# A change to a kernel

A Trainium2 kernel in Tile. Each change is traced through the code before it is run; then its result is given, and at the end why.

## The inputs

From the reference program:

~~~python
D_MODEL = 1024
BATCH = 1
SEQ = 256
DEPTH = 2
D_MIX = D_MODEL
D_A = D_MIX // 4
H_A = 4
HD_A = D_A // H_A
CHUNK = 128
D_B = D_MIX // 2
H_B = 4
DH_B = D_B // (2 * H_B)
D_C = D_MIX // 4
G_C = 4
GD_C = D_C // G_C
POOL_WINDOWS = (2, 4, 8, 16)
D_IN = 2 * D_A + 3 * D_B + D_C
Q_BLOCK = 128
NUM_BUCKETS = 32
MAX_EXACT = NUM_BUCKETS // 2
MAX_DISTANCE = 128
D_FF = 2816
N_EXPERTS = 8
TOP_K = 2
D_FF_EXPERT = 3584
N_DENSE = (DEPTH + 1) // 2
N_MOE = DEPTH // 2
ALPHA = (2 * DEPTH) ** 0.25
BETA = (8 * DEPTH) ** -0.25
EPS = 1e-5
kernel_name = "hybrid_gmlp_diffattn_pool_moe_deepnorm"
F32 = jnp.float32
_drawn_inputs = setup_inputs
def setup_inputs(seed: int = 0) -> dict:
    key = jax.random.key(seed)
    ks = jax.random.split(key, 24)
    nrm = lambda k, shape, sc: jax.random.normal(k, shape, F32) * sc
    return {
        "x": nrm(ks[0], (BATCH, SEQ, D_MODEL), 1.0),
        "w_in": nrm(ks[1], (DEPTH, D_MODEL, D_IN), D_MODEL ** -0.5),
        "w_out": nrm(ks[2], (DEPTH, D_MIX, D_MODEL), BETA * D_MIX ** -0.5),
        "gmlp_ws": nrm(ks[3], (DEPTH, H_A, CHUNK, CHUNK), CHUNK ** -0.5),
        "gmlp_bs": 1.0 + nrm(ks[4], (DEPTH, H_A, CHUNK), 0.02),
        "lam_q1": nrm(ks[5], (DEPTH, DH_B), 0.1),
        "lam_k1": nrm(ks[6], (DEPTH, DH_B), 0.1),
        "lam_q2": nrm(ks[7], (DEPTH, DH_B), 0.1),
        "lam_k2": nrm(ks[8], (DEPTH, DH_B), 0.1),
        "diff_subln_g": 1.0 + nrm(ks[9], (DEPTH, 2 * DH_B), 0.02),
        "rel_bias": nrm(ks[10], (NUM_BUCKETS, H_B), 0.5),
        "pool_w": nrm(ks[11], (DEPTH, G_C, GD_C, GD_C), GD_C ** -0.5),
        "pool_scale": 1.0 + nrm(ks[12], (DEPTH, D_C), 0.1),
        "ln1_g": 1.0 + nrm(ks[13], (DEPTH, D_MODEL), 0.02),
        "ln1_b": nrm(ks[14], (DEPTH, D_MODEL), 0.02),
        "ln2_g": 1.0 + nrm(ks[15], (DEPTH, D_MODEL), 0.02),
        "ln2_b": nrm(ks[16], (DEPTH, D_MODEL), 0.02),
        "ffn_w1": nrm(ks[17], (N_DENSE, D_MODEL, D_FF), D_MODEL ** -0.5),
        "ffn_w3": nrm(ks[18], (N_DENSE, D_MODEL, D_FF), D_MODEL ** -0.5),
        "ffn_w2": nrm(ks[19], (N_DENSE, D_FF, D_MODEL), BETA * D_FF ** -0.5),
        "router_w": nrm(ks[20], (N_MOE, D_MODEL, N_EXPERTS), D_MODEL ** -0.5),
        "moe_w1": nrm(ks[21], (N_MOE, N_EXPERTS, D_MODEL, D_FF_EXPERT), D_MODEL ** -0.5),
        "moe_w3": nrm(ks[22], (N_MOE, N_EXPERTS, D_MODEL, D_FF_EXPERT), D_MODEL ** -0.5),
        "moe_w2": nrm(ks[23], (N_MOE, N_EXPERTS, D_FF_EXPERT, D_MODEL), BETA * D_FF_EXPERT ** -0.5),
    }
def setup_inputs(seed=0):
    import zlib
    import numpy as np
    out = dict(_drawn_inputs(seed))
    spreads = {}
    factors = {'gmlp_bs': 26.165, 'lam_q1': 2.706, 'diff_subln_g': 7.128, 'pool_scale': 3.912}
    for name, (base, spread) in spreads.items():
        noise = np.random.default_rng([zlib.crc32(name.encode()), seed]).standard_normal(out[name].shape)
        drawn = base * np.exp(spread * noise) if base else spread * noise
        out[name] = __import__('jax').numpy.asarray(drawn.astype(out[name].dtype))
    for name, factor in factors.items():
        out[name] = (out[name] * factor).astype(out[name].dtype)
    return out
~~~

## The kernel

This version passes the check below. Parts that the changes do not touch are left out, as marked.

~~~python
import math
from contextlib import ExitStack
import numpy as np
import concourse.bass as bass
import concourse.tile as tile
from concourse import mybir
from concourse._compat import with_exitstack
from concourse.masks import make_identity
F32 = mybir.dt.float32
F32R = mybir.dt.float32r
I32 = mybir.dt.int32
AF = mybir.ActivationFunctionType
ALU = mybir.AluOpType
AX = mybir.AxisListType
ENG = mybir.EngineType
P = 128
D = 1024
S = 256
KC = D // P
DEPTH = 2
H = 4
D_FF = 2816
NE = 8
FE = 3584
ALPHA = (2 * DEPTH) ** 0.25
EPS = 1e-5
NEG = -1.0e30
WINDOWS = (2, 4, 8, 16)
UW = 1024
# ... lines 30 to 33 left out
def trunk_kernel(ctx: ExitStack, tc: tile.TileContext, x, w_in, w_out, gmlp_ws, gmlp_bs, lam_q1, lam_k1,
                 lam_q2, lam_k2, diff_subln_g, rel_bias, pool_w, pool_scale, ln1_g, ln1_b, ln2_g, ln2_b,
                 ffn_w1, ffn_w3, ffn_w2, router_w, moe_w1, moe_w3, moe_w2, k_misc, k_band, k_hot, out):
    nc = tc.nc
    V, A, G, T = nc.vector, nc.scalar, nc.gpsimd, nc.tensor
    raws = ctx.enter_context(tc.tile_pool(name="raws", bufs=RAW))
    splits = ctx.enter_context(tc.tile_pool(name="splits", bufs=HL))
    keep = ctx.enter_context(tc.tile_pool(name="keep", bufs=1))
    small = ctx.enter_context(tc.tile_pool(name="small", bufs=4))
    dram = ctx.enter_context(tc.tile_pool(name="dram", bufs=1, space=bass.MemoryType.DRAM))
    ps = ctx.enter_context(tc.tile_pool(name="ps", bufs=4, space=bass.MemoryType.PSUM))
    def rot(name="rot"):
        return ps.tile([P, 512], F32, tag="rot", name=name)
    def acc(name="acc"):
        return ps.tile([P, 512], F32, tag="acc", name=name)
    def w2k(name, dt=F32):
        return work[0].tile([P, 512], dt, tag="w2k", name=name)
    def f32(ap):
        return ap.bitcast(F32)
    units = []
    def add_k(w, k0, nk, c0, nco):
# ... lines 55 to 62 stand in the diff
                w1, w3, w2, f0, nf = blk
                for w in (w1, w3):
                    add_k(w, 0, KC, f0, nf)
# ... lines 66 to 72 stand in the diff
            add_k(w_in[l], 0, 8, c0, 256)
        for r in W_OUT_ROWS:
            add_k(w_out[l], r, 2, 0, D)
        add_ffn(ffn_blocks if l % 2 == 0 else moe_blocks)
    state = {"load": 0, "split": 0, "use": 0, "done": 0}
    raw_t, hl_t = {}, {}
    def pump_loads(limit=RAW):
        while state["load"] < len(units) and state["load"] - state["split"] < limit:
            u = state["load"]
            src, a = units[u]
            t = raws.tile([P, UW], F32, tag="raw", name=f"raw{u}")
# ... lines 84 to 86 left out
    def pump(limit=HL):
        pump_loads()
        while state["split"] < len(units) and state["split"] - state["done"] < limit:
            u = state["split"]
            t = raw_t.pop(u)
            hi = splits.tile([P, UW], F32R, tag="hi", name=f"hi{u}")
            lo = splits.tile([P, UW], F32R, tag="lo", name=f"lo{u}")
            A.activation(hi, t, AF.Copy)
            (G if POOL and u % POOL == POOL - 1 else V).tensor_tensor(lo, t, f32(hi), op=ALU.subtract)
            hl_t[u] = (hi, lo)
            state["split"] += 1
            pump_loads()
    def take(n):
        got = []
        for _ in range(n):
            u = state["use"]
            state["use"] += 1
            a = units[u][1]
            got.append(tuple(t.rearrange("p (a b) -> p a b", a=a) for t in hl_t.pop(u)))
        return got
    def done(n):
        state["done"] += n
        pump()
    def passes(us, xh, xl, cols=slice(None)):
        pairs, k0 = [], 0
        for wh, wl in us:
            ks = range(wh.shape[1])
            pairs += [(x_(k0 + k), wh[:, k, cols]) for k in ks for x_ in (xh, xl)]
            pairs += [(xh(k0 + k), wl[:, k, cols]) for k in ks]
            k0 += len(ks)
        return pairs
    def mm(o, pairs, start=True, stop=True):
        for i, (st, mv) in enumerate(pairs):
            T.matmul(o, st, mv, start=start and i == 0, stop=stop and i == len(pairs) - 1)
    def split_to(hi, lo, src):
        A.activation(hi, src, AF.Copy)
        V.tensor_tensor(lo, src, f32(hi), op=ALU.subtract)
    xcur = keep.tile([P, 2, D], F32, name="xcur")
    for tb in range(2):
# ... lines 126 to 142 left out
    prep = pre.enter_context(tc.tile_pool(name="prep", bufs=1))
# ... lines 144 to 157 left out
    band = prep.tile([P, 4, 384], F32, name="band")
    nc.sync.dma_start(out=band, in_=k_band)
    wpool = prep.tile([P, DEPTH, 2, P], F32, name="wpool")
# ... lines 161 to 165 left out
    def bcast(v):
        ts = []
        for i in range(2):
            t = w2k("lnp")
            nc.gpsimd.dma_start(out=t, in_=bass.AP(tensor=v.tensor, offset=v.offset + 512 * i, ap=[[0, P], [1, 512]]))
            ts.append(t)
        return ts
    def xt_tiles(name):
        return (keep.tile([P, KC, S], F32R, tag="xTh", name=name + "h"),
                keep.tile([P, KC, S], F32R, tag="xTl", name=name + "l"))
    def transpose_x(dst, tb, c0, c1, plain=None):
        for c in range(c0, c1, 4):
            pt = rot("pxT")
            for k in range(4):
                T.transpose(pt[:, k * P:(k + 1) * P], xcur[:, tb, (c + k) * P:(c + k + 1) * P], ident)
            v = pt.rearrange("p (k t) -> p k t", k=4)
            sl = slice(tb * P, (tb + 1) * P)
            if plain is not None:
                A.activation(plain[:, c:c + 4, :], v, AF.Copy)
            if dst is not None:
                split_to(dst[0][:, c:c + 4, sl], dst[1][:, c:c + 4, sl], v)
    xT = xt_tiles("xT0")
    transpose_x(xT, 0, 0, 8)
    pump(1)
    transpose_x(xT, 1, 0, 8)
    pump()
    colT = prep.tile([P, 14], F32, name="colT")
    tbias = prep.tile([P, H, 384], F32, name="tbias")
    def parameters():
        pc = rot("pcols")
        T.transpose(pc[:, 0:14], cols, ident[0:14, 0:14])
        V.tensor_copy(colT, pc[:, 0:14])
        rbb = w2k("rbb")[0:33, :].rearrange("p (h t) -> p h t", h=H)
        V.tensor_copy(rbb, rb[:, :, None].to_broadcast([33, H, P]))
        scratch = dram.tile([H, P, 384], F32, name="scratch")
        for h in range(H):
            pr = rot("pR")
            T.matmul(pr[:, 0:384], rbb[:, h, :], hot, start=True, stop=True)
            rr = w2k("rr")
            A.activation(rr[:, 0:384], pr[:, 0:384], AF.Copy)
            nc.gpsimd.dma_start(out=scratch[h], in_=rr[:, 0:384])
            sc = scratch[h]
# ... lines 208 to 227 stand in the diff
            us = take(2)
            pq = rot("p" + nm)
            for hh in range(2):
                mm(pq[:, hh * S:(hh + 1) * S],
                   [(w, d) for d, w in passes(us, lambda k: xh[:, k, :], lambda k: xl[:, k, :],
                                              slice(hh * P, (hh + 1) * P))])
            t = w2k(nm)
            A.activation(t, pq, AF.Copy)
            qkv[nm] = t.rearrange("p (h t) -> p h t", h=2)
            done(2)
# ... lines 238 to 244 stand in the diff
            pS = [acc("pS") for _ in range(2)]
            e = prep.tile([P, 2, 384], F32, tag="e", name="e", bufs=4)
            for qb in range(2):
                nk = P * (qb + 1)
                for m in range(2):
                    sl = slice(m * 64, (m + 1) * 64)
                    T.matmul(pS[m][:, qb * P:qb * P + nk], q[sl, h % 2, qb * P:(qb + 1) * P], k[sl, h % 2, 0:nk],
# ... lines 252 to 280 stand in the diff
                for kb in range(qb + 1):
                    i = qb + kb
                    T.matmul(po[:, h * P:(h + 1) * P], aT[h][:, i * P:(i + 1) * P],
                             vt[h // 2][:, kb * 256 + (h % 2) * P:kb * 256 + (h % 2) * P + P],
# ... lines 285 to 292 stand in the diff
            V.tensor_reduce(ms, sq.rearrange("p (h d) -> p h d", h=H), axis=AX.X, op=ALU.add)
            G.tensor_scalar(ms, ms, 1.0 / P, EPS, op0=ALU.mult, op1=ALU.add)
            G.tensor_tensor(ms, ms, mhalf[:, 0:H], op=ALU.pow)
            V.tensor_tensor(ov, ov, ms[:, :, None].to_broadcast([P, H, P]), op=ALU.mult)
            pt = acc("poT")
            for h in range(H):
                T.transpose(pt[:, h * P:(h + 1) * P], o[:, h * P:(h + 1) * P], ident)
            for q in range(2):
                hi, lo = mix[1 + q]
                pv = pt[:, q * S:(q + 1) * S].rearrange("p (h t) -> p h t", h=2)
                ts = slice(qb * P, (qb + 1) * P)
                A.activation(hi[:, :, ts], pv, AF.Copy, scale=gl)
                V.scalar_tensor_tensor(lo[:, :, ts], pv, gl, f32(hi)[:, :, ts], op0=ALU.mult, op1=ALU.subtract)
# ... lines 306 to 330 stand in the diff
        junk = w2k("junk")[:, 0:64]
        for i in range(2):
            V.scalar_tensor_tensor(junk, lamv[:, 2 * i, l], 1.0, lamv[:, 2 * i + 1, l], op0=ALU.mult, op1=ALU.mult,
                                   accum_out=ssum[:, i:i + 1])
        nlam = small.tile([P, 1], F32, tag="nlam", name="nlam")
        A.activation(ssum, ssum, AF.Exp)
        V.scalar_tensor_tensor(nlam, ssum[:, 1:2], -lami, ssum[:, 0:1], op0=ALU.add, op1=ALU.subtract)
        gl = small.tile([P, 1], F32, tag="gl", name="gl")
        V.tensor_scalar(gl, colT[:, 8 + l:9 + l], 1.0 - lami, None, op0=ALU.mult)
        wsT = prep.tile([P, H, P], F32, tag="wsT", name="wsT")
        wm = ws_l[:, l]
        G.affine_select(out=wm, in_=wm, pattern=[[0, H], [-1, P]], compare_op=ALU.is_ge, fill=0.0, base=0,
                        channel_multiplier=1)
        unit_T("q0")
        pw = acc("pw")
# ... lines 346 to 381 stand in the diff
        v8 = v.rearrange("p (a d) -> p a d", d=64)
        sv = small.tile([P, 8], F32, tag="sv", name="sv")
        V.tensor_reduce(sv, v8, axis=AX.X, op=ALU.add)
        V.tensor_scalar(sv, sv, -1.0 / 64, None, op0=ALU.mult)
        V.tensor_tensor(v8, v8, sv[:, :, None].to_broadcast([P, 8, 64]), op=ALU.add)
        sq = w2k("sqv")
        A.activation(sq, v, AF.Square)
        V.tensor_reduce(sv, sq.rearrange("p (a d) -> p a d", d=64), axis=AX.X, op=ALU.add)
# ... lines 390 to 409 stand in the diff
            T.matmul(pg[:, h * P:(h + 1) * P].rearrange("p (a d) -> p a d", a=2), wsT[:, h, :],
                     v3[:, :, h * 64:(h + 1) * 64], start=True, stop=True)
        ya = w2k("ya")
        for h in range(H):
            V.scalar_tensor_tensor(ya.rearrange("p (a c) -> p a c", a=2)[:, :, h * 64:(h + 1) * 64],
                                   pg[:, h * P:(h + 1) * P].rearrange("p (a d) -> p a d", a=2),
# ... lines 416 to 460 stand in the diff
        pt = rot("pgT")
        for c in range(nf // P):
            T.transpose(pt[:, c * P:(c + 1) * P], g[:, c * P:(c + 1) * P], ident)
        gh, gl_ = w2k("gTh", F32R), w2k("gTl", F32R)
        split_to(gh[:, 0:nf], gl_[:, 0:nf], pt[:, 0:nf])
        return gh, gl_
    def y_mm(accs, gh, gl_, us, first, last):
# ... lines 468 to 474 stand in the diff
        tsl = [slice(tb * P, (tb + 1) * P) for tb in range(2)]
        gs = {}
        for j in range(n):
            nf = ffn_blocks[j][4]
            nu = nf // P
            if j == 0:
                w1, w3 = take(nu), take(nu)
                gs[j] = []
                for tb in range(2):
                    p1, p3 = rot("h1"), rot("h3")
# ... lines 485 to 496 stand in the diff
            for tb in range(2):
                p1 = rot("h1")
                h_mm(p1, xh, xl, tsl[tb], w1, nf)
                s = w2k("s")
                A.activation(s[:, 0:nf], p1[:, 0:nf], AF.Silu)
                ss.append(s)
            done(nu)
            gT = [turn_g(gs[j - 1][tb], ffn_blocks[j - 1][4]) for tb in range(2)]
            w3 = take(nu)
            for tb in range(2):
                p3 = rot("h3")
                h_mm(p3, xh, xl, tsl[tb], w3, nf)
                V.tensor_tensor(ss[tb][:, 0:nf], ss[tb][:, 0:nf], p3[:, 0:nf], op=ALU.mult)
            gs[j] = ss
            done(nu)
            w2 = take(ffn_blocks[j - 1][4] // P)
            if j < n - 1:
                for tb in range(2):
                    y_mm(accs[tb], *gT[tb], w2, j == 1, False)
                done(len(w2))
            else:
# ... lines 518 to 556 stand in the diff
    counts = moe.tile([P, NE], I32, name="counts")
# ... lines 558 to 564 stand in the diff
        V.tensor_copy(lg, pl[:, tb * NE:(tb + 1) * NE])
        lj = lg[:, None, :].to_broadcast([P, NE, NE])
        le = lg[:, :, None].to_broadcast([P, NE, NE])
        c1 = w2k("c1")[:, 0:64].rearrange("p (a b) -> p a b", a=NE)
        c2 = w2k("c2")[:, 0:64].rearrange("p (a b) -> p a b", a=NE)
        V.tensor_tensor(c1, lj, le, op=ALU.is_gt)
        V.tensor_tensor(c2, lj, le, op=ALU.is_equal)
        V.tensor_tensor(c2, c2, tri8, op=ALU.mult)
        V.tensor_tensor(c1, c1, c2, op=ALU.add)
        rank = small.tile([P, NE], F32, tag="rank", name="rank")
        V.tensor_reduce(rank, c1, axis=AX.X, op=ALU.add)
        V.tensor_scalar(sel[:, tb], rank, 2.0, None, op0=ALU.is_lt)
        mx = small.tile([P, 1], F32, tag="mxr", name="mxr")
        V.tensor_reduce(mx, lg, axis=AX.X, op=ALU.max, negate=True)
        A.activation(lg, lg, AF.Exp, bias=mx)
        sm = small.tile([P, 1], F32, tag="smr", name="smr")
        V.scalar_tensor_tensor(lg, lg, 1.0, sel[:, tb], op0=ALU.mult, op1=ALU.mult, accum_out=sm)
        V.reciprocal(sm, sm)
        V.tensor_scalar(gates[:, tb], lg, sm, None, op0=ALU.mult)
    pk = rot("pslot")
    T.matmul(pk[:, 0:NE], upper, sel[:, 0], start=True, stop=True)
    T.matmul(pk[:, NE:2 * NE], ones, sel[:, 0], start=True, stop=False)
    T.matmul(pk[:, NE:2 * NE], upper, sel[:, 1], start=False, stop=True)
    T.matmul(pk[:, 2 * NE:3 * NE], ones, sel[:, 0], start=True, stop=False)
    T.matmul(pk[:, 2 * NE:3 * NE], ones, sel[:, 1], start=False, stop=True)
    V.tensor_copy(counts, pk[:, 2 * NE:3 * NE])
    few = moe.tile([P, 2, NE], F32, name="few")
    V.tensor_scalar(few[:, 0], pk[:, 2 * NE:3 * NE], 64.5, None, op0=ALU.is_lt)
# ... lines 593 to 598 stand in the diff
    warm = small.tile([P, 1], F32, tag="warm", name="warm")
    A.activation(warm, gates[:, 1, 0:1], AF.Silu)
    xgs = [[moe.tile([P, KC, P], F32R, tag=f"xg{q}{i}", name=f"xg{q}{i}") for i in range(4)] for q in range(2)]
    gs = [[moe.tile([P, 512], F32, tag=f"g{q}{i}", name=f"g{q}{i}") for i in range(2)] for q in range(2)]
    hB = [moe.tile([P, 512], F32, tag=f"hB{i}", name=f"hB{i}") for i in range(2)]
    gT = [moe.tile([P, 512], F32R, tag=f"gT{i}", name=f"gT{i}") for i in range(4)]
    yacc = [[acc("py") for _ in range(2)] for _ in range(2)]
    for t in xgs[0] + xgs[1]:
        G.memset(f32(t)[:, 0, 0:1], 0.0)
    for t in gs[0] + gs[1] + hB:
        G.memset(t[:, 0:1], 0.0)
    for t in gT:
        G.memset(f32(t)[:, 0:1], 0.0)
# ... lines 612 to 614 left out
    cnt = [nc.values_load(counts[0:1, e:e + 1], engines=[ENG.PE, ENG.Activation, ENG.DVE], min_val=0, max_val=S,
                          skip_runtime_bounds_check_because=why) for e in range(NE)]
    def evac_gather(xg, i0, phi, plo, c, narrow):
        a, b_ = phi.rearrange("p (k t) -> p k t", k=4), plo.rearrange("p (k t) -> p k t", k=4)
        if narrow:
            A.activation(xg[i0][:, c:c + 4, 0:64], a[:, :, 0:64], AF.Copy)
            A.activation(xg[i0][:, c:c + 4, 64:128], b_[:, :, 64:128], AF.Copy)
        else:
            A.activation(xg[i0][:, c:c + 4, :], a, AF.Copy)
            A.activation(xg[i0 + 1][:, c:c + 4, :], b_, AF.Copy)
    def gather_sel(e):
        iot = w2k("iot")[:, 0:S]
        for b_ in range(2):
            sl = slice(b_ * P, (b_ + 1) * P)
            V.scalar_tensor_tensor(iot[:, sl], fold[:, sl], few[:, b_, e:e + 1], iota[:, sl], op0=ALU.mult, op1=ALU.add)
        se = moe.tile([P, 2, S], F32R, tag="se", name="se")
        for tb in range(2):
            V.tensor_scalar(se[:, tb], iot, slot[:, tb, e:e + 1], None, op0=ALU.is_equal)
        st = moe.tile([P, 2, S], F32R, tag="ste", name="ste", bufs=2)
# ... lines 634 to 639 left out
    def gather(e, se, c):
        xg = xgs[e % 2]
        def block(b_, narrow):
            pair = []
            for i in range(2):
                pgt = rot("pxg")
                for k in range(4):
                    for tb in range(2):
                        T.matmul(pgt[:, k * P:(k + 1) * P], x1[i][:, tb, (c + k) * P:(c + k + 1) * P],
                                 se[:, tb, b_ * P:(b_ + 1) * P], start=(tb == 0), stop=(tb == 1))
                pair.append(pgt)
            evac_gather(xg, 2 * b_, *pair, c, narrow)
        by_count(cnt[e], block)
    def evac_y(accs):
        yh = [w2k("yh", F32R) for _ in range(2)]
        yl = [w2k("yl", F32R) for _ in range(2)]
        for hf in range(2):
            split_to(yh[hf], yl[hf], accs[hf])
        return yh, yl
    def scatter(e, sb, y, st):
        yh, yl = y
        for tb in range(2):
            for hf in range(2):
                po = rot("psc")
                T.matmul(po, st[:, sb, tb * P:(tb + 1) * P], yh[hf], start=True, stop=False)
                T.matmul(po, st[:, sb, tb * P:(tb + 1) * P], yl[hf], start=False, stop=True)
                xs = xcur[:, tb, hf * 512:(hf + 1) * 512]
                V.scalar_tensor_tensor(xs, po, gates[:, tb, e:e + 1], xs, op0=ALU.mult, op1=ALU.add)
# ... lines 668 to 670 left out
        with cond.Else():
            block(0, False)
            with tc.If(n > P):
                with tc.If(n <= 192) as c2:
                    block(1, True)
                with c2.Else():
                    block(1, False)
    nb = FE // 512
    n = NE * nb
    every = slice(0, P)
# ... lines 681 to 686 stand in the diff
        pt = rot("pgT")
        if narrow:
            for k, h in enumerate((g, hB[b_])):
                for c in range(4):
                    T.matmul(pt[:, k * 256 + c * 64:k * 256 + (c + 1) * 64], h[:, c * P:(c + 1) * P], pairs,
                             start=True, stop=True)
            t = w2k("t")[:, 0:256]
            A.activation(t, pt[:, 0:256], AF.Silu)
            V.tensor_tensor(t, t, pt[:, 256:512], op=ALU.mult)
            tv = t.rearrange("p (c t) -> p c t", c=4)
            h3 = hi.rearrange("p (c t) -> p c t", c=4)
            V.tensor_copy(h3[:, :, 0:64], tv)
            V.tensor_tensor(h3[:, :, 64:128], tv, f32(hi).rearrange("p (c t) -> p c t", c=4)[:, :, 0:64], op=ALU.subtract)
        else:
            for c in range(4):
                T.transpose(pt[:, c * P:(c + 1) * P], g[:, c * P:(c + 1) * P], ident)
            split_to(hi, lo, pt)
    def h_block(xg, b_, narrow, us, name):
        ph = rot(name)
        if narrow:
            x0 = xg[2 * b_]
            mm(ph, [(x0[:, 2 * i + k, :], w[:, k, :]) for i in range(4) for w in us[i] for k in range(2)])
        else:
            h_mm(ph, xg[2 * b_], xg[2 * b_ + 1], every, us, 512)
        return ph
    def y_block(accs, j, b_, narrow, us, first, last):
        hi, lo = gT[2 * b_], gT[2 * b_ + 1]
        if narrow:
            for hf in range(2):
                mm(accs[hf], [(hi[:, i * P:(i + 1) * P], w[:, 0, hf * 512:(hf + 1) * 512]) for i in range(4) for w in us[i]],
                   first, last)
        else:
            y_mm(accs, hi, lo, us, first, last)
    ctx.enter_context(tc.manual_schedule())
    y_e = None
    for j in range(n + 1):
        e, i = divmod(j, nb)
        pe, pi = divmod(j - 1, nb)
        if j < n:
            xg = xgs[e % 2]
            us = take(4)
            def h1(b_, narrow):
                ph = h_block(xg, b_, narrow, us, "h1")
# ... lines 730 to 735 left out
            done(4)
        if j < n:
            us = take(4)
            def h3(b_, narrow):
                ph = h_block(xg, b_, narrow, us, "h3")
                if narrow:
                    A.activation(hB[b_], ph, AF.Copy)
                else:
                    d = gs[j % 2][b_]
                    V.tensor_tensor(d, d, ph, op=ALU.mult)
            by_count(cnt[e], h3)
            done(4)
        if j:
            us = take(4)
# ... lines 750 to 757 left out
            by_count(cnt[e], lambda b_, narrow: turn_block(j, b_, narrow))
        if e + 1 < NE:
            if i == 2:
                sel_e[e + 1] = gather_sel(e + 1)
            elif i in (3, 4):
                gather(e + 1, sel_e[e + 1][0], 4 * (i - 3))
        if j:
            done(4)
    scatter(NE - 1, 0, y_e, sel_e[NE - 1][1])
    with tc.If(cnt[NE - 1] > P):
# ... lines 768 to 775 stand in the diff
    misc[:, 0:128] = r[:, None] < r[None, :]
    misc[:, 128:384] = np.arange(256)[None, :]
    misc[:, 384:640] = -64.0 * ((np.arange(256) // 64) % 2)[None, :]
    e = np.arange(NE)
    misc[:, 640:704] = (e[None, :] < e[:, None]).astype(np.float32).reshape(1, 64)
    misc[:, 704:768] = (r[:, None] % 64) == np.arange(64)[None, :]
    band = np.zeros((P, 4, 384), np.float32)
    s, t = np.arange(P)[:, None], np.arange(256)[None, :]
    for g, w in enumerate(WINDOWS):
        cnt = np.minimum(t + 1, w).astype(np.float32)
        inside = (t >= s) & (t - s < w)
        band[:, g, 0:256] = inside * (np.float32(1) / cnt) - (s == t)
        t2 = t[:, 0:128]
        inside = (t2 >= s) & (t2 - s < w)
        band[:, g, 256:384] = inside * np.float32(1.0 / w) - (s == t2)
    dist = 255 - np.arange(384)
    nn = np.maximum(dist, 0)
    nf = np.maximum(nn, 1).astype(np.float32)
    large = 16 + (np.log(nf / np.float32(16)) / np.float32(math.log(128 / 16)) * np.float32(16)).astype(np.int32)
# ... lines 795 to 801 left out
    return {"k_misc": misc, "k_band": band, "k_hot": hot}
_INS = ["x", "w_in", "w_out", "gmlp_ws", "gmlp_bs", "lam_q1", "lam_k1", "lam_q2", "lam_k2", "diff_subln_g", "rel_bias",
        "pool_w", "pool_scale", "ln1_g", "ln1_b", "ln2_g", "ln2_b", "ffn_w1", "ffn_w3", "ffn_w2", "router_w",
        "moe_w1", "moe_w3", "moe_w2"]
_OUTS = [((1, S, D), "float32")]
def kernel(**inputs):
# ... lines 808 to 813 left out
    for name, v in data.items():
        a = np.ascontiguousarray(v)
        arrays[f"in_{name}_dram"] = a
        args.append(nc.dram_tensor(f"in_{name}_dram", a.shape, mybir.dt.from_np(a.dtype), kind="ExternalInput").ap())
    for i, (shape, dtype) in enumerate(_OUTS):
        dt = mybir.dt.from_np(np.dtype(dtype))
        args.append(nc.dram_tensor(f"out_{i}_dram", shape, dt, kind="ExternalOutput").ap())
# ... lines 821 to 824 left out
~~~

## The check

Each version is built for the chip and then run in the instruction-level simulator with its race detector on. The run must end, and the outputs must be finite and agree with the reference within bounds. A version can fail by a data race, a semaphore race, a deadlock, NaN or inf, wrong values, a read of memory that it has not written, or a refusal by the build. The simulator fills memory that was never written with NaN and refuses most reads of bytes that still belong to an earlier tile. Tile gives a tile its slot at its first write; tiles of one tag take their slots in the order in which the code first writes them, while other ready work may be reordered; a deadlock over slots is found when the kernel is built.

## Change 1, to the kernel above

~~~diff
--- before.py
+++ after.py
@@ -55,8 +55,8 @@
         step = UW // nco
         for k in range(k0, k0 + nk, step):
             units.append((w[k * P:(k + step) * P, c0:c0 + nco].rearrange("(c p) f -> p c f", p=P), step))
-    W_IN_COLS = [2048, 1536, 512, 1024, 768, 1280, 256, 0, 1792]
-    W_OUT_ROWS = [6, 0, 2, 4]
+    W_IN_COLS = [1536, 1792, 512, 1024, 768, 1280, 256, 0, 2048]
+    W_OUT_ROWS = [2, 4, 0, 6]
     def add_ffn(blocks):
         for j, blk in enumerate(blocks + [None]):
             if blk is not None:
@@ -66,7 +66,7 @@
             if j:
                 w1, w3, w2, f0, nf = blocks[j - 1]
                 add_k(w2, f0 // P, nf // P, 0, D)
-    ffn_blocks = [(ffn_w1[0], ffn_w3[0], ffn_w2[0], f0, nf) for f0, nf in [(0, 256)] + [(f, 512) for f in range(256, D_FF, 512)]]
+    ffn_blocks = [(ffn_w1[0], ffn_w3[0], ffn_w2[0], f0, nf) for f0, nf in [(0, 512), (512, 512), (1024, 256), (1280, 512), (1792, 512), (2304, 512)]]
     moe_blocks = [(moe_w1[0, e], moe_w3[0, e], moe_w2[0, e], f0, 512) for e in range(NE) for f0 in range(0, FE, 512)]
     for l in range(DEPTH):
         for c0 in W_IN_COLS:
@@ -208,20 +208,33 @@
             for o, c0, c1 in ((255, 0, 128), (127, 128, 384)):
                 nc.gpsimd.dma_start(out=tbias[:, h, c0:c1],
                                     in_=bass.AP(tensor=sc.tensor, offset=sc.offset + o, ap=[[383, P], [1, c1 - c0]]))
-    def layer_norm(tb, g, b):
-        st = small.tile([P, 2, 6], F32, tag="st", name="st")
-        for i in range(2):
-            V.bn_stats(st[:, i, :], xcur[:, tb, i * 512:(i + 1) * 512])
-        mv = small.tile([P, 2], F32, tag="mv", name="mv")
-        V.bn_aggr(mv, st)
+    def residual(tb, hf, acc_, sums):
+        xs = xcur[:, tb, hf * 512:(hf + 1) * 512]
+        V.scalar_tensor_tensor(xs, xs, ALPHA, acc_, op0=ALU.mult, op1=ALU.add, accum_out=sums[:, hf:hf + 1])
+    def layer_norm(tb, sums, g, b, after_half=None):
+        nmu = small.tile([P, 2], F32, tag="nmu", name="nmu")
+        V.tensor_scalar(nmu[:, 1:2], sums[:, 0:1], sums[:, 1:2], -1.0 / (32 * D), op0=ALU.add, op1=ALU.mult)
+        V.tensor_scalar(nmu[:, 0:1], sums[:, 0:1], sums[:, 1:2], -1.0 / D, op0=ALU.add, op1=ALU.mult)
+        sq = small.tile([P, 2], F32, tag="sq", name="sq")
         rs = small.tile([P, 1], F32, tag="rs", name="rs")
-        G.tensor_scalar(rs, mv[:, 1:2], EPS, None, op0=ALU.add)
+        halves = [xcur[:, tb, i * 512:(i + 1) * 512] for i in range(2)]
+        for i, v in enumerate(halves):
+            junk = w2k("junk")
+            A.activation(junk, v, AF.Square, bias=nmu[:, 1:2], scale=1.0 / 32, accum_out=sq[:, i:i + 1])
+        for i, v in enumerate(halves):
+            V.scalar_tensor_tensor(v, v, nmu[:, 0:1], g[i], op0=ALU.add, op1=ALU.mult)
+        G.tensor_scalar(rs, sq[:, 0:1], sq[:, 1:2], EPS, op0=ALU.add, op1=ALU.add)
         G.tensor_tensor(rs, rs, mhalf[:, 0:1], op=ALU.pow)
-        for i in range(2):
-            v = xcur[:, tb, i * 512:(i + 1) * 512]
-            V.scalar_tensor_tensor(v, v, mv[:, 0:1], g[i], op0=ALU.subtract, op1=ALU.mult)
+        for i, v in enumerate(halves):
             V.scalar_tensor_tensor(v, v, rs, b[i], op0=ALU.mult, op1=ALU.add)
-    def mixer(l, xT, after_block):
+            if after_half:
+                after_half(i)
+    def add_norm(tb, accs, g, b):
+        sums = small.tile([P, 2], F32, tag="sums", name="sums")
+        for hf in range(2):
+            residual(tb, hf, accs[hf], sums)
+        layer_norm(tb, sums, g, b)
+    def mixer(l, xT, after_block, turn_0, g, b):
         xh, xl = xT
         qkv = {}
         def unit_T(nm):
@@ -238,7 +251,7 @@
         def unit_N(pv, us, tb):
             sl = slice(tb * P, (tb + 1) * P)
             mm(pv[:, tb * 256:(tb + 1) * 256], passes(us, lambda k: xh[:, k, sl], lambda k: xl[:, k, sl]))
-        r1 = [small.tile([P, H], F32, tag="r1", name="r1") for _ in range(2)]
+        rc = small.tile([P, H, 2, 2], F32, tag="rc", name="rc")
         aT = {}
         def soft(h):
             q, k = qkv[f"q{h // 2}"], qkv[f"k{h // 2}"]
@@ -252,29 +265,29 @@
                              start=True, stop=True)
             for m in range(2):
                 V.scalar_tensor_tensor(e[:, m, :], pS[m][:, 0:384], 0.125, tbias[:, h, :], op0=ALU.mult, op1=ALU.add)
+            evs = [e[:, :, 0:P], e[:, :, P:3 * P]]
+            mx = small.tile([P, 2, 2], F32, tag="mx", name="mx")
+            sm = small.tile([P, 2, 2], F32, tag="sm", name="sm")
             for qb in range(2):
-                nk = P * (qb + 1)
-                ev = e[:, :, qb * P:qb * P + nk]
-                mx = small.tile([P, 2], F32, tag="mx", name="mx")
-                V.tensor_reduce(mx, ev, axis=AX.X, op=ALU.max, negate=True)
-                sm = small.tile([P, 2], F32, tag="sm", name="sm")
+                V.tensor_reduce(mx[:, qb], evs[qb], axis=AX.X, op=ALU.max, negate=True)
                 for m in range(2):
-                    A.activation(ev[:, m, :], ev[:, m, :], AF.Exp, bias=mx[:, m:m + 1], accum_out=sm[:, m:m + 1])
-                rc = small.tile([P, 2], F32, tag="rc", name="rc")
-                V.reciprocal(rc, sm)
-                V.tensor_copy(r1[qb][:, h:h + 1], rc[:, 0:1])
-                cf = small.tile([P, 1], F32, tag="cf", name="cf")
-                V.scalar_tensor_tensor(cf, sm[:, 0:1], nlam, rc[:, 1:2], op0=ALU.mult, op1=ALU.mult)
-                V.scalar_tensor_tensor(ev[:, 0, :], ev[:, 1, :], cf, ev[:, 0, :], op0=ALU.mult, op1=ALU.add)
+                    A.activation(evs[qb][:, m, :], evs[qb][:, m, :], AF.Exp, bias=mx[:, qb, m:m + 1],
+                                 accum_out=sm[:, qb, m:m + 1])
+            V.reciprocal(rc[:, h], sm)
+            cf = small.tile([P, 2], F32, tag="cf", name="cf")
+            V.scalar_tensor_tensor(cf, sm[:, :, 0], nlam, rc[:, h, :, 1], op0=ALU.mult, op1=ALU.mult)
+            for qb in range(2):
+                ev = evs[qb]
+                V.scalar_tensor_tensor(ev[:, 0, :], ev[:, 1, :], cf[:, qb:qb + 1], ev[:, 0, :],
+                                       op0=ALU.mult, op1=ALU.add)
             aT[h] = e
         def turn(h):
             pa = acc("pa")
             for i in range(3):
                 T.transpose(pa[:, i * P:(i + 1) * P], aT[h][:, 0, i * P:(i + 1) * P], ident)
             t = w2k("aT")
-            V.tensor_copy(t[:, 0:384], pa[:, 0:384])
+            A.activation(t[:, 0:384], pa[:, 0:384], AF.Copy)
             aT[h] = t
-        o_n = []
         def attend(qb):
             po = acc("po")
             for h in range(H):
@@ -285,8 +298,8 @@
                              start=(kb == 0), stop=(kb == qb))
             o = w2k("o")
             ov = o.rearrange("p (h d) -> p h d", h=H)
-            V.tensor_tensor(ov, po.rearrange("p (h d) -> p h d", h=H), r1[qb][:, :, None].to_broadcast([P, H, P]),
-                            op=ALU.mult)
+            V.tensor_tensor(ov, po.rearrange("p (h d) -> p h d", h=H),
+                            rc[:, :, qb, 0][:, :, None].to_broadcast([P, H, P]), op=ALU.mult)
             sq = w2k("sq")
             A.activation(sq, o, AF.Square)
             ms = small.tile([P, H], F32, tag="ms", name="ms")
@@ -306,25 +319,22 @@
         def mix_pair():
             return [w2k("mix", F32R).rearrange("p (c t) -> p c t", c=2) for _ in range(2)]
         mix = [None] * 4
-        wc, wv0 = take(2), take(2)
-        pcc, pv = rot("pcc"), rot("pV0")
+        wv = [take(2) for _ in range(2)]
+        pvs = [rot("pV") for _ in range(2)]
         if l == 0:
-            for tb in range(2):
-                unit_N(pcc, wc, tb)
-            for tb in range(2):
-                unit_N(pv, wv0, tb)
+            for q in range(2):
+                for tb in range(2):
+                    unit_N(pvs[q], wv[q], tb)
+            parameters()
         else:
             for tb in range(2):
-                unit_N(pcc, wc, tb)
-                unit_N(pv, wv0, tb)
+                for q in range(2):
+                    unit_N(pvs[q], wv[q], tb)
                 if tb == 0:
                     after_block()
-        if l == 0:
-            parameters()
-        ct, v0 = w2k("ct"), w2k("V0")
-        A.activation(ct, pcc, AF.Copy)
-        A.activation(v0, pv, AF.Copy)
-        vt = [v0]
+        vt = [w2k("V") for _ in range(2)]
+        for q in range(2):
+            A.activation(vt[q], pvs[q], AF.Copy)
         done(4)
         lami = 0.8 - 0.6 * math.exp(-0.3 * l)
         ssum = small.tile([P, 2], F32, tag="lsum", name="lsum")
@@ -346,36 +356,19 @@
         for h in range(H):
             T.transpose(pw[:, h * P:(h + 1) * P], wm[:, h, :], ident)
         A.activation(wsT, pw.rearrange("p (h t) -> p h t", h=H), AF.Copy)
-        pp = acc("pp")
-        for g in range(4):
-            o = (g % 2) * 64
-            q = g // 2
-            T.matmul(pp[o:o + 64, q * S:(q + 1) * S], ct[:, g * 64:(g + 1) * 64], band[:, g, 0:256],
-                     start=True, stop=False)
-            T.matmul(pp[o:o + 64, q * S + P:(q + 1) * S], ct[:, 256 + g * 64:256 + (g + 1) * 64], band[:, g, 256:384],
-                     start=False, stop=True)
-        yc = w2k("yc")
-        A.activation(yc, pp, AF.Copy)
         unit_T("k0")
-        pz = acc("pz")
-        for q in range(2):
-            T.matmul(pz[:, q * S:(q + 1) * S], wpool[:, l, q, :], yc[:, q * S:(q + 1) * S], start=True, stop=True)
-        mix[3] = mix_pair()
-        for q in range(2):
-            scl = colT[:, 10 + 2 * l + q:11 + 2 * l + q]
-            hi, lo = mix[3]
-            A.activation(hi[:, q, :], pz[:, q * S:(q + 1) * S], AF.Copy, scale=scl)
-            V.scalar_tensor_tensor(lo[:, q, :], pz[:, q * S:(q + 1) * S], scl, f32(hi)[:, q, :],
-                                   op0=ALU.mult, op1=ALU.subtract)
+        soft(0)
         unit_T("q1")
-        soft(0)
+        soft(1)
         unit_T("k1")
-        soft(1)
+        soft(2)
         pv = rot("pv")
         w = take(2)
         unit_N(pv, w, 0)
         turn(0)
+        soft(3)
         unit_N(pv, w, 1)
+        turn(1)
         v = w2k("v")
         A.activation(v, pv, AF.Gelu)
         done(2)
@@ -390,20 +383,25 @@
         G.tensor_scalar(sv, sv, 1.0 / 64, EPS, op0=ALU.mult, op1=ALU.add)
         G.tensor_tensor(sv, sv, mhalf, op=ALU.pow)
         V.tensor_tensor(v8, v8, sv[:, :, None].to_broadcast([P, 8, 64]), op=ALU.mult)
-        soft(2)
         pu = rot("pu")
         w = take(2)
         unit_N(pu, w, 0)
-        turn(1)
+        turn(2)
+        turn(3)
+        mix[1], mix[2] = mix_pair(), mix_pair()
+        attend(0)
         unit_N(pu, w, 1)
         u = w2k("u")
         A.activation(u, pu, AF.Gelu)
         done(2)
-        soft(3)
-        pv = rot("pV1")
+        attend(1)
+        pcc = rot("pcc")
         w = take(2)
-        unit_N(pv, w, 0)
-        turn(2)
+        unit_N(pcc, w, 0)
+        unit_N(pcc, w, 1)
+        ct = w2k("ct")
+        A.activation(ct, pcc, AF.Copy)
+        done(2)
         v3 = v.rearrange("p (a c) -> p a c", a=2)
         pg = acc("pg")
         for h in range(H):
@@ -416,45 +414,54 @@
                                    colT[:, l * H + h:l * H + h + 1],
                                    u.rearrange("p (a c) -> p a c", a=2)[:, :, h * 64:(h + 1) * 64],
                                    op0=ALU.add, op1=ALU.mult)
-        unit_N(pv, w, 1)
-        v1 = w2k("V1")
-        A.activation(v1, pv, AF.Copy)
-        vt.append(v1)
+        ws = [take(2) for _ in range(3)]
+        accs = [[rot("ph") for _ in range(2)] for _ in range(2)]
+        def out_rows(tb, i):
+            hi, lo = mix[W_OUT_ROWS[i] // 2]
+            sl = slice(tb * P, (tb + 1) * P)
+            for hf in range(2):
+                mm(accs[tb][hf], passes(ws[i], lambda k: hi[:, k, sl], lambda k: lo[:, k, sl],
+                                        slice(hf * 512, (hf + 1) * 512)), i == 0, i == 3)
+        out_rows(0, 0)
+        pp = acc("pp")
+        for gr in range(4):
+            o = (gr % 2) * 64
+            q = gr // 2
+            T.matmul(pp[o:o + 64, q * S:(q + 1) * S], ct[:, gr * 64:(gr + 1) * 64], band[:, gr, 0:256],
+                     start=True, stop=False)
+            T.matmul(pp[o:o + 64, q * S + P:(q + 1) * S], ct[:, 256 + gr * 64:256 + (gr + 1) * 64], band[:, gr, 256:384],
+                     start=False, stop=True)
+        yc = w2k("yc")
+        A.activation(yc, pp, AF.Copy)
+        out_rows(1, 0)
         done(2)
-        turn(3)
-        pt = rot("pya")
+        pt = acc("pya")
         for tb in range(2):
             for c in range(2):
                 T.transpose(pt[:, c * S + tb * P:c * S + (tb + 1) * P], ya[:, tb * 256 + c * P:tb * 256 + (c + 1) * P], ident)
         mix[0] = mix_pair()
         split_to(mix[0][0], mix[0][1], pt.rearrange("p (c t) -> p c t", c=2))
-        mix[1], mix[2] = mix_pair(), mix_pair()
-        ws = [take(2) for _ in range(4)]
-        def out_rows(accs, i, tb):
-            hi, lo = mix[W_OUT_ROWS[i] // 2]
-            sl = slice(tb * P, (tb + 1) * P)
-            for hf in range(2):
-                mm(accs[hf], passes(ws[i], lambda k: hi[:, k, sl], lambda k: lo[:, k, sl],
-                                    slice(hf * 512, (hf + 1) * 512)), i == 0, i == 3)
-        attend(0)
-        accs = [[rot("ph") for _ in range(2)] for _ in range(2)]
-        out_rows(accs[0], 0, 0)
-        attend(1)
-        for i in range(1, 4):
-            out_rows(accs[0], i, 0)
-        g = bcast(ln1_g[l])
-        b = bcast(ln1_b[l])
-        for i in range(4):
-            out_rows(accs[1], i, 1)
-            if i == 0:
-                residual(0, accs[0])
-                layer_norm(0, g, b)
-            done(2)
-        return accs[1], g, b
-    def residual(tb, accs):
-        for hf in range(2):
-            xs = xcur[:, tb, hf * 512:(hf + 1) * 512]
-            V.scalar_tensor_tensor(xs, xs, ALPHA, accs[hf], op0=ALU.mult, op1=ALU.add)
+        pz = acc("pz")
+        for q in range(2):
+            T.matmul(pz[:, q * S:(q + 1) * S], wpool[:, l, q, :], yc[:, q * S:(q + 1) * S], start=True, stop=True)
+        mix[3] = mix_pair()
+        for q in range(2):
+            scl = colT[:, 10 + 2 * l + q:11 + 2 * l + q]
+            hi, lo = mix[3]
+            A.activation(hi[:, q, :], pz[:, q * S:(q + 1) * S], AF.Copy, scale=scl)
+            V.scalar_tensor_tensor(lo[:, q, :], pz[:, q * S:(q + 1) * S], scl, f32(hi)[:, q, :],
+                                   op0=ALU.mult, op1=ALU.subtract)
+        out_rows(0, 1)
+        ws.append(take(2))
+        out_rows(0, 2)
+        out_rows(0, 3)
+        add_norm(0, accs[0], g, b)
+        out_rows(1, 1)
+        done(2)
+        out_rows(1, 2)
+        turn_0()
+        out_rows(1, 3)
+        add_norm(1, accs[1], g, b)
     def h_mm(ph, xh, xl, tsl, us, nf):
         mm(ph[:, 0:nf], passes(us, lambda k: xh[:, k, tsl], lambda k: xl[:, k, tsl]))
     def turn_g(g, nf):
@@ -468,7 +475,7 @@
         for hf in range(2):
             mm(accs[hf], passes(us, lambda k: gh[:, k * P:(k + 1) * P], lambda k: gl_[:, k * P:(k + 1) * P],
                                 slice(hf * 512, (hf + 1) * 512)), first, last)
-    def dense_ffn(xT, after_block, after_y):
+    def dense_ffn(xT, after_block, after_y, between):
         xh, xl = xT
         accs = [[acc("py") for _ in range(2)] for _ in range(2)]
         n = len(ffn_blocks)
@@ -485,12 +492,14 @@
                     h_mm(p1, xh, xl, tsl[tb], w1, nf)
                     s = w2k("s")
                     A.activation(s[:, 0:nf], p1[:, 0:nf], AF.Silu)
+                    if tb:
+                        done(nu)
                     h_mm(p3, xh, xl, tsl[tb], w3, nf)
                     V.tensor_tensor(s[:, 0:nf], s[:, 0:nf], p3[:, 0:nf], op=ALU.mult)
                     gs[j].append(s)
                     if tb == 0:
                         after_block()
-                done(2 * nu)
+                done(nu)
                 continue
             ss = []
             w1 = take(nu)
@@ -518,39 +527,41 @@
                 w2b = take(nu)
                 for tb in range(2):
                     y_mm(accs[tb], *gT[tb], w2, False, False)
+                    if tb:
+                        between()
+                        done(len(w2))
                     if tb == 0:
                         gT2 = [turn_g(gs[j][t], nf) for t in range(2)]
                     y_mm(accs[tb], *gT2[tb], w2b, False, True)
                     after_y(tb, accs[tb])
-                done(len(w2) + len(w2b))
-    acc1, g, b = mixer(0, xT, lambda: None)
-    x1T = xt_tiles("x1T")
-    transpose_x(x1T, 0, 0, 8)
-    residual(1, acc1)
-    layer_norm(1, g, b)
+                done(len(w2b))
+    x1T = []
+    def turn_x1():
+        x1T.append(xt_tiles("x1T"))
+        transpose_x(x1T[0], 0, 0, 8)
+    mixer(0, xT, None, turn_x1, bcast(ln1_g[0]), bcast(ln1_b[0]))
+    done(4)
     g2, b2 = bcast(ln2_g[0]), bcast(ln2_b[0])
     xT1 = []
-    def after_y(tb, accs):
-        residual(tb, accs)
-        layer_norm(tb, g2, b2)
-        if tb == 0:
-            xT1.append(xt_tiles("xT1"))
-    dense_ffn(x1T, lambda: transpose_x(x1T, 1, 0, 8), after_y)
+    def between():
+        xT1.append(xt_tiles("xT1"))
+        transpose_x(xT1[0], 0, 0, 8)
+    dense_ffn(x1T[0], lambda: transpose_x(x1T[0], 1, 0, 8), lambda tb, accs: add_norm(tb, accs, g2, b2), between)
     xT = xT1[0]
-    transpose_x(xT, 0, 0, 8)
-    acc1, g, b = mixer(1, xT, lambda: transpose_x(xT, 1, 0, 8))
-    residual(1, acc1)
-    layer_norm(1, g, b)
+    x1p = []
+    def turn_x2():
+        x1p.append(keep.tile([P, KC, S], F32, tag="xTl", name="x1T"))
+        transpose_x(None, 0, 0, 8, plain=x1p[0][:, :, 0:P])
+    mixer(1, xT, lambda: transpose_x(xT, 1, 0, 8), turn_x2, bcast(ln1_g[1]), bcast(ln1_b[1]))
     pre.close()
     moe = ctx.enter_context(tc.tile_pool(name="moe", bufs=1))
     work[0] = ctx.enter_context(tc.tile_pool(name="mwork", bufs=7))
     rw = moe.tile([P, KC, NE], F32, name="rw")
     nc.gpsimd.dma_start(out=misc, in_=k_misc)
     nc.gpsimd.dma_start(out=rw, in_=router_w[0].rearrange("(c p) e -> p c e", p=P))
-    x1T = [moe.tile([P, KC, P], F32, tag=f"xg0{tb}", name=f"x1T{tb}") for tb in range(2)]
-    for tb in range(2):
-        transpose_x(None, tb, 0, 8, plain=x1T[tb])
-    x1 = (keep.tile([P, 2, D], F32R, tag="xTh", name="x1h"), keep.tile([P, 2, D], F32R, tag="xTl", name="x1l"))
+    x1T = x1p[0]
+    transpose_x(None, 1, 0, 8, plain=x1T[:, :, P:S])
+    x1h = keep.tile([P, 2, D], F32R, tag="xTh", name="x1h")
     sel = moe.tile([P, 2, NE], F32, name="sel")
     gates = moe.tile([P, 2, NE], F32, name="gates")
     slot = moe.tile([P, 2, NE], F32, name="slot")
@@ -558,7 +569,7 @@
     pl = rot("plog")
     for tb in range(2):
         for k in range(KC):
-            T.matmul(pl[:, tb * NE:(tb + 1) * NE], x1T[tb][:, k, :], rw[:, k, :],
+            T.matmul(pl[:, tb * NE:(tb + 1) * NE], x1T[:, k, tb * P:(tb + 1) * P], rw[:, k, :],
                      start=(k == 0), stop=(k == KC - 1))
     for tb in range(2):
         lg = small.tile([P, NE], F32, tag="lg", name="lg")
@@ -593,6 +604,7 @@
     V.tensor_scalar(few[:, 1], pk[:, 2 * NE:3 * NE], 192.5, None, op0=ALU.is_lt)
     V.scalar_tensor_tensor(slot, pk[:, 0:2 * NE].rearrange("p (a e) -> p a e", a=2), 1.0, sel, op0=ALU.add, op1=ALU.mult)
     V.tensor_scalar(slot, slot, -1.0, None, op0=ALU.add)
+    x1 = (x1h, keep.tile([P, 2, D], F32R, tag="xTl", name="x1l"))
     for tb in range(2):
         split_to(x1[0][:, tb], x1[1][:, tb], xcur[:, tb])
     V.tensor_scalar(xcur, xcur, ALPHA, None, op0=ALU.mult)
@@ -681,6 +693,7 @@
     sel_e = {0: gather_sel(0)}
     gather(0, sel_e[0][0], 0)
     gather(0, sel_e[0][0], 4)
+    done(6)
     def turn_block(j, b_, narrow):
         hi, lo = gT[2 * b_], gT[2 * b_ + 1]
         g = gs[j % 2][b_]
@@ -768,8 +781,13 @@
         scatter(NE - 1, 1, evac_y(yacc[1]), sel_e[NE - 1][1])
     g2, b2 = bcast(ln2_g[1]), bcast(ln2_b[1])
     for tb in range(2):
-        layer_norm(tb, g2, b2)
-        nc.sync.dma_start(out=out[0, tb * P:(tb + 1) * P, :], in_=xcur[:, tb, :])
+        sums = small.tile([P, 2], F32, tag="sums", name="sums")
+        for hf in range(2):
+            V.tensor_reduce(sums[:, hf:hf + 1], xcur[:, tb, hf * 512:(hf + 1) * 512], axis=AX.X, op=ALU.add)
+        def store(hf):
+            hs = slice(hf * 512, (hf + 1) * 512)
+            nc.sync.dma_start(out=out[0, tb * P:(tb + 1) * P, hs], in_=xcur[:, tb, hs])
+        layer_norm(tb, sums, g2, b2, store)
 def shape_constants():
     misc = np.zeros((P, 768), np.float32)
     r = np.arange(P)
~~~

### Trace

1. The hunks, in order.
- `W_IN_COLS`, `W_OUT_ROWS`: stream order of weight units.
- `ffn_blocks`: the 256-wide block moves to index 2.
- `residual`, `layer_norm`, `add_norm`: sums through `accum_out`, small tags `nmu`, `sq`, `sums`; `mixer` gains arguments.
- `rc` is one [P,H,2,2] tile replacing `r1`; `soft`, `turn`, `attend` change.
- Mixer start: two V projections. Mixer middle: softs and attends earlier, pcc last. Mixer end: `ws`, `accs`, pool branch, `done` calls.
- `dense_ffn`: `done` split up, `between`.
- Top level: `turn_x1`, `turn_x2`, a plain x1T in tag `xTl`, x1l made later.
- `done(6)` before the MoE loop.
- Final norm stores by halves.

2. Do takes match the stream? 256 columns give step 4, so 8/4 = 2 units per W_IN entry. The order 1536, 1792, 512, 1024, 768, 1280, 256, 0, 2048 meets V, V, q0, k0, q1, k1, v, u, pcc. W_OUT rows [2,4,0,6] give `mix[1]`, `mix[2]`, `mix[0]`, `mix[3]`; `ws` takes three pairs, then `ws.append(take(2))` before `out_rows(0, 3)`. They match: 26 units per layer.

3. FFN blocks: 0+512, 512+512, 1024+256, 1280+512, 1792+512, 2304+512 = 2816. A 512 block has 4 units for w1, a 256 block has 2; `nu = nf // P` gives 4 and 2. w2 gives `nf // P` units of step 1. The first block now takes 8 units, and the last pair w2 and w2b is also 8, as it already was.

4. `layer_norm`: `nmu[:, 1:2]` = -mean/32. Square(x/32 - mean/32) summed over 1024 values is the variance. The in-place v write follows both Squares in the code, so tracking orders it. `rs` = sq0+sq1+EPS, then pow with mhalf. GpSimd touches SBUF only. The values are right.

5. `soft`: `evs` slices are columns 0:128 and 128:384, the same as before. `mx[:, qb]` is [P,2]. `cf` = sm0 * nlam / sm1 for both blocks; every operand is [P,2] with a [P,1] scalar. `attend` reads `rc[:, :, qb, 0]`, H values with step 4, after all four softs. `attend(0)` reads aT of all heads after `turn(3)` and both V tiles. Nothing is missing.

6. PSUM: `rot` has 4 slots. `accs` fills all four; `pp`, `pya` and `pz` moved to `acc`, so none of them wants a fifth. `turn_0` needs `rot("pxT")` twice: `add_norm(0, accs[0], ...)` stands earlier and frees two. `out_rows(1, 0)` and `out_rows(0, 0)` write different banks, each group opening with `i == 0` and closing with `i == 3`. In pp the start and stop flags are those of the removed code.

7. `xTh` and `xTl` have one slot each. `turn_x1` stands after every unit_N and unit_T read of xT. `between` stands after all `h_mm` reads of x1T. `turn_x2` puts the plain x1T in `xTl`; `x1l` is made only after the `pl` matmuls have read it. Columns 0:P are written from xcur block 0, normalised by then, and P:S after the mixer returns. `x1T[0]` block 1 is written by `after_block` at tb == 0, ahead of the tb == 1 reads. No unwritten read turns up.

8. The `w2k` pressure: ln1 tiles (4) now live through the whole mixer. The work pool's size is in left-out lines, so no sum can be formed.

9. Credits. `pump` splits while `state["split"] - state["done"] < limit` with limit HL, and `splits` has `bufs=HL` per tag. The scheme holds only while done never exceeds the number of units whose reads are already issued. Mixer: `done(4)`, four `unit_T` with 2 each (8), v 2, u 2, pcc 2, making 18. Then `done(2)` after `out_rows(1, 0)` and `done(2)` after `out_rows(1, 1)`: 22 of 26. The old mixer gave 18 + 4*2 = 26.

10. Is the missing 4 restored? For layer 0, `done(4)` follows `mixer(0, ...)`: balanced at 26. In dense_ffn, block 0 gives nu + nu = 8 for 8 taken; later blocks give nu after w1, nu after w3 and len(w2); the last gives len(w2) once, at tb == 1, and len(w2b). Balanced.

11. For layer 1 nothing follows the mixer until `done(6)` after the two gathers. gather takes no units; it reads x1 and se. So done goes from U-4 to U+2, where U is the count of units taken. Could the extra 2 be owed from elsewhere? The counts in steps 9 and 10 leave only 4 owed; the old code reached this place with zero, and its MoE loop pairs each `take(4)` with a `done(4)`.

12. Consequence: the pump in `done(6)` runs until split = U+2+HL. Live slots hold units U to U+HL-1, none of them yet read. Splitting U+HL calls `splits.tile(... tag="hi")` and `A.activation(hi, t, AF.Copy)`, whose first write needs the slot of unit U. That slot is released only after unit U's readers, the h1 matmuls of j = 0. Those stand later, inside `by_count` conditionals and after `tc.manual_schedule()`.

13. Could the scheduler pull those matmuls forward? They are inside runtime If blocks, which are scheduled as discrete units, and the manual section keeps code order. The split stands before them in straight-line code. On the ACT queue, strict FIFO by the Trainium skill's PSUM page, the split activation stands ahead of the evacuations that the branches issue. The same holds at each later `done`: the pump stays two units too far ahead. So the write waits for a release that only later code can give.

14. The rest: the final `tensor_reduce` fills both sums columns before `layer_norm`; `store` is called at once for each half, with the current tb, after that half's last write. The DMA slices match out.

15. Weighing: values, shapes and banks close. The one fault is the over-credit of 2 units at `done(6)`, independent of timing and of HL's value, since pool depth and pump limit are the same constant. It does not become a data overwrite, because the slot wait guards the bytes. The forecast is a deadlock over slots of `hi`/`lo`, found at the build.

Verdict before the run: it deadlocks (chance of passing: 4 in 100).

### Result

The version deadlocked.

~~~text
DeadlockException: Deadlock detected!
Tile hi130_4239 (needed by I-4241, InstActivation from kernel.py::94) is waiting for a slot of tag 'hi' of pool 'splits' (bufs=8); all of that tag's slots are held by hi122_4098, hi123_4104, hi124_4110, hi125_4116, hi126_4122, hi127_4128, hi128_4227, hi129_4233.
Tile raw140_4243 (needed by I-4244, InstDMACopy from kernel.py::84) is waiting for a slot of tag 'raw' of pool 'raws' (bufs=10); all of that tag's slots are held by raw130_3671, raw131_3677, raw132_4102, raw133_4108, raw134_4114, raw135_4120, raw136_4126, raw137_4132, raw138_4231, raw139_4237.
If the tiles on a line above must be live at the same time, raise bufs= for their tag or give some of them another tag.
  line 839, in kernel: with tile.TileContext(nc) as tc:
~~~

## Trying a fix

Step 11 found the extra credit of 2 at `done(6)`. MoE units start at 118; after the first `done(4)`, done is 124 instead of 122, so `pump` splits `hi130`, which needs the slot of `hi122`, read only by the later h3. The `raw140` line follows. The repair credits the owed 4.

~~~diff
--- before.py
+++ after.py
@@ -694,5 +694,5 @@
     gather(0, sel_e[0][0], 0)
     gather(0, sel_e[0][0], 4)
-    done(6)
+    done(4)
     def turn_block(j, b_, narrow):
         hi, lo = gT[2 * b_], gT[2 * b_ + 1]
~~~

With `done(4)` the loop starts at done 118 and split 126. After h1 it reaches 122 and 130, so `hi129` takes the slot of `hi121`, already read, and every later pair stays balanced. The `raw` wait clears with the splits. The risk left is a fault hidden behind this stop: `w2k` pressure in the left-out pool, or values in the new norm. The message names neither, and the recounts close. Chance of passing: 91 in 100.

The patched version passed the check.

The run confirms that crediting 4 cures the slot fault for the check; nothing was run on a chip. It adds no order beyond the balanced credit and undoes no part of the change except two prefetches ahead of a free slot. The same `done(4)` could stand right after `mixer(1, ...)`, as it does for layer 0; no run tried that. The pass covers the hunks together and proves none of them alone.

## Why change 1 failed

The rule comes from the code: `pump` splits while `state["split"] - state["done"] < limit`, and that limit, `HL`, is also the pool's `bufs`. A split is therefore sure of a slot, without any reordering, only if `done` never exceeds the units whose reads already stand in the code. Outside the manually scheduled section a small excess may still build, as the splits of `done(6)` show. Before the change, each mixer credited all 26 of its units before it returned, so the MoE loop started with credit equal to the units taken.

On a chip. The build stops while the instructions are being ordered, so no program exists and nothing reaches a chip.

The trace in hindsight. The forecast was right. Step 11 decided it: four units owed, six credited.

Step 12 counts rightly: U+HL is 126, and hi126 needs the slot of hi118, which the h1 matmuls read. That wait was not the one that stopped the build, since the message shows hi126 and hi127 holding slots. The stop is hi130, split by the first `done(4)` in the loop.

Step 6 is false where it says that `pp` and `pz` moved to `acc`: the removed lines already read `pp = acc("pp")` and `pz = acc("pz")`. Only `pya` moved, from `rot`. Its conclusion that none of the three wants a fifth `rot` slot holds.

Step 13 places the split ahead of the h1 matmuls in the code, which is true, but its conclusion for `done(6)` failed: the slots of units 118 to 121 were released. Likely the splits of `done(6)`, written before `tc.manual_schedule()`, could be placed after h1; the scheduler's order is not printed. Step 13's remark on each later `done` names the kind of place that stopped.

Step 8 was left open over left-out lines; the patched version's pass settles its space doubt for the build.

To carry over. When a change moves or resizes `done` calls that meter a rotating tile pool, keep running totals of taken and credited units at every call, and check that the credit never passes the units whose reads already stand in the code, especially entering a manually scheduled section.
